# Encoder layer with convolution, banded attention and a sixteen-expert feed-forward

A Trainium2 kernel in raw Bass, and a series of changes to it. Each change is traced through the code, then its result is given.

The kernel computes a convolution branch and a banded attention branch, mixes them, normalises the rows and sends them through a routed feed-forward with sixteen experts. The matmul operands of `mm3` are split into a high and a low part, and it adds three products in PSUM. The expert part walks over tiles of 128 routed rows: Pool gathers the rows and accumulates results into `acc_dram` by indirect DMA, Tensor transposes and multiplies, Scalar makes the high parts, and low parts come from subtractions. The first three tiles are unrolled, and the rest run in `Fori(3, MAX_TILES)` under `If(i < total)`. Counting semaphores such as `tx_done`, `gu_hi`, `dn_done`, `y_ok` and `y_out` order the engines, and a last pass over `xf` applies the final normalisation.

## The inputs

The reference program's inputs, by name, type and shape:

~~~text
x: float32 [1, 1024, 1024]
w_in: float32 [1, 1024, 4608]
b_in: float32 [1, 4608]
w_dw: float32 [1, 31, 512]
b_dw: float32 [1, 512]
ln_conv_g: float32 [1, 512]
ln_conv_b: float32 [1, 512]
w_conv_out: float32 [1, 512, 1024]
rel_bias: float32 [1, 8, 513]
w_attn_out: float32 [1, 512, 1024]
w_o: float32 [1, 1024, 1024]
b_o: float32 [1, 1024]
ln1_g: float32 [1, 1024]
ln1_b: float32 [1, 1024]
w_router: float32 [1024, 16]
b_router: float32 [16]
w_gate_up: float32 [1, 16, 1024, 1024]
w_down: float32 [1, 16, 512, 1024]
ln2_g: float32 [1, 1024]
ln2_b: float32 [1, 1024]
~~~

## The kernel

This version passes the check below. Parts that the changes do not touch are left out, as marked.

~~~python
import numpy as np
import concourse.bass as bass
from concourse import mybir
from contextlib import ExitStack
F32 = mybir.dt.float32
F32R = mybir.dt.float32r
I32 = mybir.dt.int32
U32 = mybir.dt.uint32
ALU = mybir.AluOpType
ACT = mybir.ActivationFunctionType
AX = mybir.AxisListType
P = 128
D = 1024
SEQ = 1024
KC = D // P
TT = SEQ // P
HALF = 512
DC = 512
CB = DC // P
CW = 31
PAD = CW - 1
HEADS, HD = 8, 64
PAIRS = HEADS // 2
BANDT = 5
BANDW = BANDT * P
SCALE = HD ** -0.5
NE, NGRP, EPG = 16, 4, 4
FF = 512
FC = FF // P
MAX_TILES = NE + (2 * SEQ - 1) // P
TAB = 32
WROWS = KC + FC
ALPHA = 2.0 ** 0.25
EPS = 1e-5
MASKED = -1e30
RING, RAWS = 4, 2
N_GLU = 2 * CB
N_SEG = 2 + 2 * 2
N_ATT = 2 * N_SEG
FIRST_OUT = N_GLU + N_ATT
FIRST_WO = FIRST_OUT + 3 * KC
N_BLOCKS = FIRST_WO + KC
# ... lines 43 to 54 left out
C_ID, C_TRI, C_IOTA, C_TOK, C_THR, C_UPTO, C_BEFORE, C_EARLIER = 0, 128, 256, 384, 392, 400, 656, 720
C_WIDTH = 736
C_SPARE = C_THR + 7
C_REST = C_WIDTH - C_TRI
# ... lines 59 to 70 left out
def encoder_layer(nc, xT, x, wblk, b_in, dw, dwb, lncg, lncb, relb, b_o, ln1_g, ln1_b,
                  w_r, b_r, wexp, ln2_g, ln2_b, consts, out):
    x1_dram = nc.dram_tensor("x1_rows", (SEQ, D), F32, kind="Internal").ap()
    acc_dram = nc.dram_tensor("acc_rows", (SEQ + P, D), F32, kind="Internal").ap()
    ctx = ExitStack()
    with ctx:
        ARENA = 207 * 1024 + 512
        arena = ctx.enter_context(nc.sbuf_tensor("arena", [P, ARENA], mybir.dt.uint8))
        base = nc.sbuf_base - ARENA
        KB = 1024
        def at(name, shape, dt, kb):
            size = int(np.prod(shape[1:])) * 4
            assert kb * KB + size <= ARENA, name
            return nc.alloc_sbuf_tensor_at(name, shape, dt, offset=base + int(kb * KB))
# ... lines 85 to 149 left out
        def tiny(name, shape, dt=F32):
            nonlocal small
            t = at(name, shape, dt, small)
            small += -(-int(np.prod(shape[1:])) * 4 // 32) * 32 / KB
            return t
# ... lines 155 to 180 left out
        ps = ctx.enter_context(nc.psum_tensor("ps", [P, 8, HALF], F32))
        psf = ps[:, :, :].rearrange("p b n -> p (b n)")
        def sem(name):
            return ctx.enter_context(nc.semaphore(name))
# ... lines 185 to 213 left out
        def blk(n):
            return n + 1 - sum(2 for s in range(2) if n > N_GLU + N_SEG * s)
        def wait_used(eng, n):
            s, r = divmod(n - N_GLU, N_SEG)
            if 0 <= s < 2 and r < 2:
                eng.wait_ge(v_done, TT * (s + 1))
            elif n >= FIRST_WO:
                eng.wait_ge(wo_done, TT)
            else:
                eng.wait_ge(blk_used, blk(n))
        def tiles_of(c):
            return max(0, c - BANDT + 1), min(c, BANDT - 1) + 1
        def chunks(c):
            return (tiles_of(c)[1] + 1) // 2
        def chunks_before(n):
            return sum(chunks(i % TT) for i in range(n))
        def chunk(n, j):
            w = min(2, tiles_of(n % TT)[1] - 2 * j)
            return 4 + j, 2 * P * w, w
        moe_parts = moe(nc, sem, locals())
        with nc.Block() as block:
            @block.sync
            def _(sp):
                def load_block(n):
                    if n >= RAWS:
                        sp.wait_ge(w_lo, n - RAWS + 1)
                    sp.dma_start(raw[:, n % RAWS], wblk[n]).then_inc(raw_in[n % RAWS], 16)
                def load_bias(b):
                    if b:
                        sp.wait_ge(s_max, 2 * TT * b)
                    sp.dma_start(bias[:], relb[b]).then_inc(bias_in, 16)
# ... lines 245 to 284 left out
            def _(pool):
# ... lines 286 to 289 left out
                def split_block(n):
                    own = n - FIRST_WO - RING
                    hi, lo = (wh2[:, own], wl2[:, own]) if own >= 0 else (wh[:, n % RING], wl[:, n % RING])
                    pool.wait_ge(raw_in[n % RAWS], 16 * (n // RAWS + 1))
                    if own >= 0:
                        wait_used(pool, FIRST_WO - 1)
                    elif n >= RING:
                        wait_used(pool, n - RING)
                    pool.tensor_scalar(hi, raw[:, n % RAWS], 1.0, 1.0, ALU.mult, ALU.mult).then_inc(w_hi, 1)
                    pool.wait_ge(w_hi, n + 1)
                    pool.tensor_tensor(lo, raw[:, n % RAWS], hi, ALU.subtract).then_inc(w_lo, 1)
                def conv_taps(j, k0, k1):
                    pool.wait_ge(u_ready, j + 1)
# ... lines 303 to 327 left out
            def _(pe):
                def mm3(o, a_h, a_l, b_h, b_l, first, last):
                    pe.matmul(o, a_h, b_h, start=first, stop=False)
                    pe.matmul(o, a_h, b_l, start=False, stop=False)
                    return pe.matmul(o, a_l, b_h, start=False, stop=last)
                def weights_left(n, bank):
                    pe.wait_ge(w_lo, n + 1)
                    s = n % RING
                    for k in range(KC):
                        if n == 0:
                            pe.wait_ge(x_lo, k + 1)
                        for h in range(2):
                            c = slice(HALF * h, HALF * h + HALF)
                            last = mm3(ps[:, bank + h, :], wh[:, s, k], wl[:, s, k], xh[:, k, c], xl[:, k, c],
                                       k == 0, k == KC - 1)
                    return last
# ... lines 344 to 366 left out
                def project_qk(b):
# ... lines 368 to 370 left out
                    for i in range(2):
                        pe.wait_ge(w_lo, n + i + 1)
                        r = (n + i) % RING
                        for h in range(2):
                            c = slice(HALF * h, HALF * h + HALF)
                            for k in range(KC):
                                last = mm3(ps[:, 2 * i + h, :], wh[:, r, k], wl[:, r, k], xh[:, k, c], xl[:, k, c],
                                           k == 0, k == KC - 1)
                            last.then_inc(blk_used if h else qk_half, 1)
                def scores(n, h):
                    b, c = divmod(n, TT)
# ... lines 382 to 414 left out
                def channel_mean(bank, src, j):
                    for h in range(2):
                        last = pe.matmul(ps[:, bank + h, :], ones_c, src[:, HALF * h:HALF * h + HALF],
                                         start=j == 0, stop=j == CB - 1)
                    return last
# ... lines 420 to 453 left out
                for j in range(KC):
# ... lines 455 to 468 left out
                    for h in range(2):
                        if j:
                            pe.wait_ge(mix2, 2 * j - 1 + h)
                        for bank, hi, lo, k0 in ((6, ah, al, CB), (4, uoh, uol, 0)):
                            c = slice(HALF * h, HALF * h + HALF)
                            for k in range(CB):
                                if j + h == 0 and bank == 4:
                                    pe.wait_ge(uo_lo, k + 1)
                                last = mm3(ps[:, bank + h, :], wh[:, s, k0 + k], wl[:, s, k0 + k],
                                           hi[:, k, c], lo[:, k, c], k == 0, k == CB - 1)
                        last.then_inc(blk_used if h else o_half, 1)
                pe.wait_ge(mixed, 2 * KC)
                for g in range(2):
# ... lines 482 to 513 left out
                def exponentials(n):
                    nt = tiles_of(n % TT)[1]
                    for h in range(2):
                        act.wait_ge(s_nmx, 2 * n + h + 1)
                        act.activation(pr[n % 2][:, h, 0:nt * P], pr[n % 2][:, h, 0:nt * P], ACT.Exp, scale=SCALE,
                                       bias=nmx[:, h:h + 1], accum_out=rs[:, h:h + 1]).then_inc(exp_done, 1)
                def probabilities(n):
                    nt = tiles_of(n % TT)[1]
                    act.wait_ge(p_inv, 2 * n + 2)
                    act.activation(pr[n % 2][:, 1, 0:nt * P], pr[n % 2][:, 1, 0:nt * P], ACT.Copy,
                                   scale=rinv[:, 1:2]).then_inc(p_ready1, 1)
                def values_out(n):
                    b, c = divmod(n, TT)
                    act.wait_ge(pv_done, n + 1)
                    if n == TT * (PAIRS - 1):
                        act.wait_ge(conv_p, CW)
                    for h in range(2):
                        r = slice(HD * h, HD * h + HD)
                        act.activation(attn[r, b, P * c:P * c + P], ps[r, 7, P * h:P * h + P],
                                       ACT.Identity, bias=b_in_t[r, 16 + b:17 + b]).then_inc(o_done, 1)
# ... lines 534 to 544 left out
                def transposed_hi(n):
                    for j in range(chunks(n % TT)):
                        bank, cols, w = chunk(n, j)
                        act.wait_ge(t_done, chunks_before(n) + j + 1)
                        if n and j == 0:
                            act.wait_ge(pv_done, n)
                        act.activation(pth[:, 2 * j:2 * j + w].rearrange("p t h q -> p (t h q)"), ps[:, bank, 0:cols],
                                       ACT.Copy).then_inc(pt_hi, 1)
# ... lines 553 to 623 left out
            def _(dve):
                for k in range(KC):
                    dve.wait_ge(x_hi, k + 1)
                    dve.tensor_tensor(xl[:, k, :], xraw[:, k, :], xh[:, k, :], ALU.subtract).then_inc(x_lo, 1)
                dve.wait_ge(init_p, 3)
                dve.wait_ge(par_in, 96)
                def glu(j):
                    dve.wait_ge(sig_ready, j + 1)
                    a = 4 * (j % 2)
                    dve.scalar_tensor_tensor(out=u[:, j, PAD:], in0=psf[:, HALF * a:HALF * a + SEQ],
                                             scalar=b_in_t[:, j:j + 1], in1=sig[:, j % 2, :],
                                             op0=ALU.add, op1=ALU.mult).then_inc(u_ready, 1)
                def conv_taps(j, k0, k1):
                    dve.wait_ge(u_ready, j + 1)
                    for k in range(k0, k1):
                        tap, w = u[:, j, k:k + SEQ], dw_t[:, j, k:k + 1]
                        if k == 0:
                            dve.tensor_scalar(cv[:, j, :], tap, w, cpar[:, 0, j:j + 1], ALU.mult, ALU.add).then_inc(conv_d, 1)
                        else:
                            dve.wait_ge(conv_d, CW * j + k)
                            dve.scalar_tensor_tensor(out=cv[:, j, :], in0=tap, scalar=w, in1=cv[:, j, :],
                                                     op0=ALU.mult, op1=ALU.add).then_inc(conv_d, 1)
# ... lines 646 to 652 left out
                def maxima(n):
                    nt = tiles_of(n % TT)[1]
                    for h in range(2):
# ... lines 656 to 662 left out
                        dve.wait_ge(s_max, m + 1)
                        dve.tensor_scalar(nmx[:, h:h + 1], mx[:, h:h + 1], -SCALE, None, ALU.mult).then_inc(s_nmx, 1)
                def probabilities(n):
                    nt = tiles_of(n % TT)[1]
                    for h in range(2):
                        m = 2 * n + h
                        dve.wait_ge(exp_done, m + 1)
                        dve.reciprocal(rinv[:, h:h + 1], rs[:, h:h + 1]).then_inc(p_inv, 1)
                        if h == 0:
                            dve.wait_ge(p_inv, m + 1)
                            dve.tensor_scalar(pr[n % 2][:, h, 0:nt * P], pr[n % 2][:, h, 0:nt * P], rinv[:, h:h + 1], None,
                                              ALU.mult).then_inc(p_ready0, 1)
                def transposed_lo(n):
                    for j in range(chunks(n % TT)):
                        bank, cols, w = chunk(n, j)
                        dve.wait_ge(pt_hi, chunks_before(n) + j + 1)
                        dve.tensor_tensor(ptl[:, 2 * j:2 * j + w].rearrange("p t h q -> p (t h q)"), ps[:, bank, 0:cols],
                                          pth[:, 2 * j:2 * j + w].rearrange("p t h q -> p (t h q)"),
                                          ALU.subtract).then_inc(pt_lo, 1)
                def qk_low(b):
                    if b == 0:
                        conv_taps(1, 24, CW)
                    conv_taps(2, 9 * b - 5 if b else 0, 9 * b + 4)
                    dve.wait_ge(bias_in, 16 * (b + 1))
                    dve.tensor_scalar(bias[:], bias[:], 1.0 / SCALE, None, ALU.mult).then_inc(bias_ok, 1)
                    dve.wait_ge(bias_ok, 3 * b + 1)
                    dve.memset(bias[0:HD, :, BANDW - HD:BANDW], MASKED).then_inc(bias_ok, 1)
                    dve.memset(bias[HD:P, :, 0:HD], MASKED).then_inc(bias_ok, 1)
                    for i, (hi, lo) in enumerate(((qh, ql), (kh, kl))):
                        col = 8 + 4 * i + b
                        for h in range(2):
                            c = slice(HALF * h, HALF * h + HALF)
                            dve.wait_ge(qk_hi, 4 * b + 2 * i + h + 1)
                            dve.scalar_tensor_tensor(out=lo[:, c], in0=ps[:, 2 * i + h, :],
                                                     scalar=b_in_t[:, col:col + 1], in1=hi[:, c],
                                                     op0=ALU.add, op1=ALU.subtract).then_inc(qk_lo, 1)
                    dve.wait_ge(bias_ok, 3 * b + 3)
                for s in range(2):
                    for t in range(TT):
                        i = TT * s + t
                        dve.wait_ge(v_hi, i + 1)
                        dve.tensor_tensor(vl[:, t, :], ps[:, 4 + t % 4, 0:2 * P], vh[:, t, :], ALU.subtract).then_inc(v_lo, 1)
                        if s == 0:
                            conv_taps(1, 8 + 2 * t, 10 + 2 * t)
# ... lines 707 to 722 left out
                for j in range(CB):
                    if j == 0:
                        dve.wait_ge(mean_done, 1)
                    dve.tensor_tensor(cv[:, j, :], cv[:, j, :], psf[:, 2 * HALF:4 * HALF], ALU.subtract).then_inc(cent, 1)
                for b in range(PAIRS):
                    dve.wait_ge(a_hi, b + 1)
                    if b == 0:
                        dve.wait_ge(pv_done, TT * PAIRS)
                    dve.tensor_tensor(al[:, b, :], attn[:, b, :], ah[:, b, :], ALU.subtract).then_inc(a_lo, 1)
                dve.wait_ge(std_done, 1)
                dve.reciprocal(rstdc[:], act_u[0][:]).then_inc(rstd_ok, 1)
# ... lines 734 to 737 left out
                for j in range(CB):
                    dve.wait_ge(uo_hi, j + 1)
                    dve.tensor_tensor(uol[:, j, :], act_u[j % 2][:], uoh[:, j, :], ALU.subtract).then_inc(uo_lo, 1)
                dve.wait_ge(a_lo, PAIRS)
                for j in range(KC):
                    dst = mixa if j < 4 else mixb
                    for h in range(2):
# ... lines 745 to 747 left out
                        if h:
                            dve.wait_ge(blk_used, blk(FIRST_OUT + 3 * j + 2))
                        else:
                            dve.wait_ge(o_half, j + 1)
                        dve.tensor_tensor(dst[:, j % 4, c], sgc[:], ps[:, 4 + h, :], ALU.mult).then_inc(mix1, 1)
# ... lines 753 to 756 left out
                for j in range(KC):
                    src = mixa if j < 4 else mixb
                    dve.wait_ge(m_hi, j + 1)
                    dve.tensor_tensor(ml[:, j, :], src[:, j % 4, :], mh[:, j, :], ALU.subtract).then_inc(m_lo, 1)
                def finish_row(t):
                    for h in range(2):
# ... lines 763 to 766 left out
                    dve.scalar_tensor_tensor(out=x1[:, t, :], in0=x1[:, t, :], scalar=mv[:, t, 0:1], in1=g1_b[:],
                                             op0=ALU.subtract, op1=ALU.mult).then_inc(ln_g, 1)
                    dve.wait_ge(sd_ok, t + 1)
                    dve.reciprocal(rstd[:, t:t + 1], rstd[:, t:t + 1]).then_inc(rst_ok, 1)
# ... lines 771 to 774 left out
                def residual(t):
                    dve.wait_ge(xres_in[t], 16)
                    dve.scalar_tensor_tensor(out=x1[:, t, :], in0=x1[:, t, :], scalar=ALPHA, in1=bo_b[:],
                                             op0=ALU.mult, op1=ALU.add).then_inc(xres_ok, 1)
# ... lines 779 to 782 left out
                        i = TT * g + t
                        c = slice(HALF * g, HALF * g + HALF)
                        if g == 0 and t + 1 < TT:
                            residual(t + 1)
                        dve.wait_ge(wo_done, i + 1)
                        if g == 0:
                            dve.wait_ge(xres_ok, t + 1)
                        dve.tensor_tensor(x1[:, t, c], x1[:, t, c], ps[:, i % 4, :], ALU.add).then_inc(wo_add, 1)
                        if g:
                            dve.wait_ge(wo_add, i + 1)
                            finish_row(t)
                moe_parts["vector"](dve)
    return nc
T_E, T_PAR, T_NEXT, T_SPLIT_DN, T_SPLIT_GU = range(5)
POOL_G = (1, 3, 5)
def moe(nc, sem, m):
    (x1, x1t, hot_a, hot_b, wr_t, ones, rt, big, gu_h, gu_l, gu_raw, dn_h, dn_l, dn_raw, xg, xgh, xgl, hb, hbh, hbl, ys,
     xf, g2_b, b2_b, cst, eps2, st6, mv, rstd, nmr, wgt, ids_i, id_now, to_i, to_now, w_slot, tab, cum_i, ends_i, rows_i, br_b,
     ps, psf, ident) = (m[k] for k in (
         "x1 x1t hot_a hot_b wr_t ones rt big gu_h gu_l gu_raw dn_h dn_l dn_raw xg xgh xgl hb hbh hbl ys "
         "xf g2_b b2_b cst eps2 st6 mv rstd nmr wgt ids_i id_now to_i to_now w_slot tab cum_i ends_i rows_i br_b "
         "ps psf ident").split())
    wexp, ln2_g, ln2_b, out, x1_dram, acc_dram = (m[k] for k in "wexp ln2_g ln2_b out x1_dram acc_dram".split())
    wr_in, wo_done, x1_ok, x1_out, acc_out, xres_ok = (m[k] for k in "wr_in wo_done x1_ok x1_out acc_out xres_ok".split())
    gu_in = [sem(f"gu_in{j}") for j in range(4)]; dn_in = sem("dn_in")
    gu_hi = sem("gu_hi"); gu_lo = sem("gu_lo")
    dn_hi = sem("dn_hi"); dn_lo = sem("dn_lo")
    xt_r = sem("xt_r"); xt_rc = sem("xt_rc"); lg_done = sem("lg_done")
    rchain = sem("rchain"); r_exp = sem("r_exp"); r_exp_in = sem("r_exp_in")
    m_ready = sem("m_ready"); pos_done = sem("pos_done"); hot = sem("hot"); ids_done = sem("ids_done")
    tables = sem("tables"); ids_ok = sem("ids_ok")
    idc = sem("idc"); toc = sem("toc"); to_set = sem("to_set"); slots_ok = sem("slots_ok"); id_set = sem("id_set"); gath = sem("gath")
    tx_done = sem("tx_done"); tx_hi = sem("tx_hi"); tx_lo = sem("tx_lo"); gu_rows = sem("gu_rows")
    silu_ok = sem("silu_ok"); h_ok = sem("h_ok")
    th_done = sem("th_done"); th_hi = sem("th_hi"); th_lo = sem("th_lo"); dn_done = sem("dn_done")
    y_ok = sem("y_ok"); y_out = sem("y_out")
    ln2_in = sem("ln2_in"); xf_in = [sem(f"xf_in{i}") for i in range(TT)]
    f_gp = sem("f_gp"); f_st = sem("f_st"); f_mv = sem("f_mv"); f_sd = sem("f_sd")
    f_rs = sem("f_rs"); f_nm = sem("f_nm"); f_ln = sem("f_ln"); f_g = sem("f_g"); f_ok = sem("f_ok"); f_out = sem("f_out")
    def const(c, n):
        return cst[:, c - C_TRI:c - C_TRI + n]
    tri, iota, tok, thr, spare = const(C_TRI, P), const(C_IOTA, P), const(C_TOK, TT), const(C_THR, 7), const(C_SPARE, 1)
    upto = const(C_UPTO, NE * NE).rearrange("p (a b) -> p a b", b=NE)
    before = const(C_BEFORE, TT * TT).rearrange("p (a b) -> p a b", b=TT)
    earlier = const(C_EARLIER, 16).rearrange("p (a b) -> p a b", b=4)
    by_te = lambda a: a.rearrange("p (t e) -> p t e", e=NE)
    by_g = lambda a: a.rearrange("p (g e) -> p g e", e=EPG)
    prob, t1, both, rk, pick0, pick1, pos, tot = (rt[:, i, :] for i in range(8))
    picks = (pick0, pick1)
    s8 = rt[:, 8, :].rearrange("p (i n) -> p i n", n=16)
    s32 = rt[:, 9, :].rearrange("p (i n) -> p i n", n=32)
    def load(eng, row, i):
        return eng.value_load(tab[0:1, row, bass.ds(i, 1)], min_val=0, max_val=NE - 1 if row == T_E else 1)
    def ends(eng):
        total = eng.value_load(cum_i[0:1, NE - 1:NE], min_val=NE, max_val=MAX_TILES)
        end2 = eng.value_load(ends_i[0:1, 0:1], min_val=NE - 2, max_val=MAX_TILES - 2)
        end1 = eng.value_load(ends_i[0:1, 1:2], min_val=NE - 1, max_val=MAX_TILES - 1)
        return total, end2, end1
    def when(eng, row, i, static, then):
        if static is not None:
            if static:
                then()
            return
        flag = load(eng, row, i)
        with eng.If(flag > 0):
            then()
        eng.nop()
    def split_gu(i):
        return True if isinstance(i, int) and i == 0 else None
    def split_dn(i):
        return {0: False, 1: True}.get(i) if isinstance(i, int) else None
    def load_gu(sp, e, par, rows_before=None):
        for j in range(4):
            if e:
                sp.wait_ge(gu_in[j], 16 * e)
            if rows_before is not None:
                sp.wait_ge(gu_rows, rows_before + (j + 1))
            sp.dma_start(gu_raw[:, par, 2 * j:2 * j + 2, :], wexp[e][:, 2 * j:2 * j + 2, :]).then_inc(gu_in[j], 16)
    def load_dn(sp, e):
        sp.dma_start(dn_raw[:], wexp[e][:, KC:WROWS, :]).then_inc(dn_in, 16)
    def sync_part(sp):
        sp.wait_ge(wo_done, 2 * TT)
        load_gu(sp, 1, 1)
        sp.wait_ge(lg_done, TT)
        sp.wait_ge(x1_out, 16 * TT)
        load_dn(sp, 0)
        sp.wait_ge(ids_done, 2)
        sp.wait_ge(tables, 1)
        for e in range(1, NE):
            if e + 1 < NE:
                load_gu(sp, e + 1, (e + 1) % 2,
                        sp.value_load(rows_i[0:1, e - 1:e], min_val=0, max_val=4 * MAX_TILES - 4))
            sp.wait_ge(dn_lo, FC * e)
            load_dn(sp, e)
        total = sp.value_load(cum_i[0:1, NE - 1:NE], min_val=NE, max_val=MAX_TILES)
        sp.wait_ge(gu_rows, 4 * total)
        sp.dma_start(g2_b[:], ln2_g.partition_broadcast(P)).then_inc(ln2_in, 16)
        sp.dma_start(b2_b[:], ln2_b.partition_broadcast(P)).then_inc(ln2_in, 16)
        sp.wait_ge(y_out, total * 16)
        for t in range(TT):
            sp.dma_start(xf[:, t, :], acc_dram[P * t:P * t + P, :]).then_inc(xf_in[t], 16)
        for t in range(TT):
            sp.wait_ge(f_ok, t + 1)
            sp.dma_start(out[P * t:P * t + P, :], xf[:, t, :]).then_inc(f_out, 16)
        sp.wait_ge(f_out, 16 * TT)
    def gu_low(eng, e, par):
        for k in range(KC):
            eng.wait_ge(gu_hi, e * KC + (k + 1))
            eng.tensor_tensor(gu_l[:, par, k, :], gu_raw[:, par, k, :], gu_h[:, par, k, :], ALU.subtract).then_inc(gu_lo, 1)
    def pool_part(pool):
        gu_low(pool, 0, 0)
        pool.wait_ge(ids_ok, 1)
        pool.wait_ge(x1_out, 16 * TT)
        pool.wait_ge(acc_out, 16 * TT)
        pool.wait_ge(xt_r, TT)
        def gather(i):
            pool.tensor_copy(id_now[:], ids_i[:, i:i + 1] if isinstance(i, int) else ids_i[:, bass.ds(i, 1)]).then_inc(idc, 1)
            pool.wait_ge(idc, i + 1)
            pool.sem_inc(id_set, 1)
            pool.indirect_dma_start(out=xg[:], out_offset=None, in_=x1_dram,
                                    in_offset=bass.IndirectOffsetOnAxis(ap=id_now[:, 0:1], axis=0)).then_inc(gath, 16)
        def store(i):
            if not (isinstance(i, int) and i == 0):
                pool.wait_ge(y_out, i * 16)
            pool.tensor_copy(to_now[:], to_i[:, i:i + 1] if isinstance(i, int) else to_i[:, bass.ds(i, 1)]).then_inc(toc, 1)
            pool.wait_ge(toc, i + 1)
            pool.wait_ge(y_ok, i + 1)
            pool.sem_inc(to_set, 1)
            pool.indirect_dma_start(out=acc_dram, out_offset=bass.IndirectOffsetOnAxis(ap=to_now[:, 0:1], axis=0),
                                    in_=ys[:], in_offset=None, compute_op=ALU.add).then_inc(y_out, 16)
        def step(i, has_store=True):
            pool.wait_ge(tx_done, i + 1)
            gather(i + 1)
            if has_store:
                store(i - 2)
        pool.wait_ge(slots_ok, 1)
        gather(0)
        total, end2, end1 = ends(pool)
        step(0, False)
        step(1, False)
        step(2)
        with pool.Fori(3, MAX_TILES) as i:
            with pool.If(i < total):
                step(i)
            pool.nop()
        store(end2)
        store(end1)
        pool.wait_ge(y_out, end1 * 16 + 16)
        pool.sem_inc(id_set, 1)
        pool.wait_ge(gath, total * 16 + 16)
        pool.sem_inc(id_set, 1)
        pool.wait_ge(ln2_in, 32)
        for t in range(TT - 1):
            if t in POOL_G:
                pool.wait_ge(f_ln, t + 1)
                pool.tensor_tensor(xf[:, t, :], xf[:, t, :], g2_b[:], ALU.mult).then_inc(f_gp, 1)
                pool.wait_ge(f_gp, POOL_G.index(t) + 1)
            else:
                pool.wait_ge(f_g, t + 1 - sum(r < t for r in POOL_G))
            pool.tensor_tensor(xf[:, t, :], xf[:, t, :], b2_b[:], ALU.add).then_inc(f_ok, 1)
    def transpose_x1(pe, t):
        pe.wait_ge(x1_ok, t + 1)
        if t:
            pe.wait_ge(xt_rc, t)
        for k in range(KC):
            last = pe.transpose(psf[:, 4 * HALF + P * k:4 * HALF + P * k + P], x1[:, t, P * k:P * k + P], ident)
        last.then_inc(xt_r, 1)
    def logits(pe, t):
        pe.wait_ge(xt_rc, t + 1)
        if t == 0:
            pe.wait_ge(wr_in, 48)
        for k in range(KC):
            last = pe.matmul(ps[:, 6, NE * t:NE * t + NE], x1t[:, k, :], wr_t[:, k, :], start=k == 0, stop=k == KC - 1)
        last.then_inc(lg_done, 1)
    def mm3(pe, o, a_h, a_l, b_h, b_l, first, last):
        pe.matmul(o, a_h, b_h, start=first, stop=False)
        pe.matmul(o, a_h, b_l, start=False, stop=False)
        return pe.matmul(o, a_l, b_h, start=False, stop=last)
    def tensor_part(pe):
        pe.wait_ge(m_ready, 1)
# ... lines 963 to 968 left out
                                 stop=c == 1 and t == TT - 1)
            last.then_inc(ids_done, 1)
        pe.wait_ge(tables, 1)
        total, end2, end1 = ends(pe)
        def transpose_x(i):
            pe.wait_ge(gath, i * 16 + 16)
            if not (isinstance(i, int) and i == 0):
                pe.wait_ge(tx_lo, i)
            for k in range(KC):
                last = pe.transpose(psf[:, P * k:P * k + P], xg[:, P * k:P * k + P], ident)
            last.then_inc(tx_done, 1)
        def up(i):
            e, par = load(pe, T_E, i), load(pe, T_PAR, i)
            pe.wait_ge(tx_lo, i + 1)
            for k in range(KC):
                pe.wait_ge(gu_lo, e * KC + (k + 1))
                for h in range(2):
                    c = slice(HALF * h, HALF * h + HALF)
                    last = mm3(pe, ps[:, 2 + h, :], xgh[:, P * k:P * k + P], xgl[:, P * k:P * k + P],
                               gu_h[:, bass.ds(par, 1), k, c], gu_l[:, bass.ds(par, 1), k, c], k == 0, k == KC - 1)
                if k % 2:
                    last.then_inc(gu_rows, 1)
        def transpose_h(i):
            pe.wait_ge(h_ok, i + 1)
            if not (isinstance(i, int) and i == 0):
                pe.wait_ge(th_lo, i)
            for k in range(FC):
                last = pe.transpose(ps[:, 4, P * k:P * k + P], hb[:, P * k:P * k + P], ident)
            last.then_inc(th_done, 1)
        def down(i):
            e = load(pe, T_E, i)
            pe.wait_ge(th_lo, i + 1)
            pe.wait_ge(dn_lo, e * FC + FC)
            if not (isinstance(i, int) and i == 0):
                pe.wait_ge(y_ok, i)
            for k in range(FC):
                for h in range(2):
                    c = slice(HALF * h, HALF * h + HALF)
                    last = mm3(pe, ps[:, 6 + h, :], hbh[:, P * k:P * k + P], hbl[:, P * k:P * k + P],
                               dn_h[:, k, c], dn_l[:, k, c], k == 0, k == FC - 1)
            last.then_inc(dn_done, 1)
        transpose_x(0)
        up(0)
        transpose_x(1)
        transpose_h(0)
        up(1)
        transpose_x(2)
        down(0)
        transpose_h(1)
        up(2)
        with pe.Fori(3, MAX_TILES) as i:
            with pe.If(i < total):
                transpose_x(i)
                down(i - 2)
# ... lines 1023 to 1028 left out
    def copy_x1t(act, t):
        act.wait_ge(xt_r, t + 1)
        if t:
            act.wait_ge(lg_done, t)
        act.activation(x1t[:, :, :].rearrange("p k c -> p (k c)"), psf[:, 4 * HALF:6 * HALF], ACT.Copy).then_inc(xt_rc, 1)
    def scalar_part(act):
        act.wait_ge(r_exp_in, 1)
        act.activation(prob, prob, ACT.Exp).then_inc(r_exp, 1)
        def gu_high(e, par, rows):
            for k in rows:
                act.wait_ge(gu_in[k // 2], e * 16 + 16)
                act.activation(gu_h[:, par, k, :], gu_raw[:, par, k, :], ACT.Copy).then_inc(gu_hi, 1)
        act.wait_ge(wo_done, 2 * TT)
        gu_high(0, 0, range(KC))
        gu_high(1, 1, range(KC))
        act.wait_ge(tables, 1)
        total, end2, end1 = ends(act)
        def x_t(i):
            act.wait_ge(tx_done, i + 1)
            if not (isinstance(i, int) and i == 0):
                act.wait_ge(gu_rows, 4 * i)
            act.activation(xgh[:], psf[:, 0:SEQ], ACT.Copy).then_inc(tx_hi, 1)
        def down_rows(i, first=False, before=None):
            e = 0 if first else load(act, T_E, i - 1)
            act.wait_ge(dn_in, e * 16 + 16)
            if not first:
                act.wait_ge(dn_done, i - 1 if before is None else before)
            for k in range(FC):
                act.activation(dn_h[:, k, :], dn_raw[:, k, :], ACT.Copy).then_inc(dn_hi, 1)
        def h_t(i):
            act.wait_ge(th_done, i + 1)
            if not (isinstance(i, int) and i == 0):
                act.wait_ge(dn_done, i)
            act.activation(hbh[:], ps[:, 4, :], ACT.Copy).then_inc(th_hi, 1)
        def gate_rows(i, rows):
            e, par = load(act, T_E, i), load(act, T_NEXT, i)
            gu_high(e + 1, bass.ds(par, 1), rows)
        def silu(i):
            act.wait_ge(gu_rows, 4 * i + 4)
            if not (isinstance(i, int) and i == 0):
                act.wait_ge(th_done, i)
            act.activation(hb[:], ps[:, 2, :], ACT.Silu).then_inc(silu_ok, 1)
        def step(i):
            first = isinstance(i, int) and i == 0
            x_t(i)
            when(act, T_SPLIT_DN, i, split_dn(i), lambda: down_rows(i, isinstance(i, int) and i == 1))
            if not first:
                h_t(i - 1)
            if not first:
                when(act, T_SPLIT_GU, i, split_gu(i), lambda: gate_rows(i, range(KC)))
            silu(i)
# ... lines 1080 to 1087 left out
        for t in range(TT):
            act.wait_ge(f_mv, t + 1)
            act.activation(rstd[:, t:t + 1], mv[:, t, 1:2], ACT.Sqrt, bias=eps2[:]).then_inc(f_sd, 1)
            act.wait_ge(f_nm, t + 1)
            act.activation(xf[:, t, :], xf[:, t, :], ACT.Identity, scale=rstd[:, t:t + 1],
                           bias=nmr[:, t:t + 1]).then_inc(f_ln, 1)
    def vector_part(dve):
        count = [0]
        V = nc.vector
        def link(ins):
            count[0] += 1
            ins.then_inc(rchain, 1)
            dve.wait_ge(rchain, count[0])
        def over(a, n, m):
            return a.unsqueeze(2).broadcast_to([P, n, m])
        def rank(dst, src, n, a4, b4):
            v = by_g(src)
            me, other = v.unsqueeze(3).broadcast_to([P, n, EPG, EPG]), v.unsqueeze(2).broadcast_to([P, n, EPG, EPG])
            a = a4.rearrange("p (g a b) -> p g a b", a=EPG, b=EPG)
            b = b4.rearrange("p (g a b) -> p g a b", a=EPG, b=EPG)
            link(V.tensor_tensor(a, other, me, ALU.is_gt))
            link(V.tensor_tensor(b, other, me, ALU.is_equal))
            link(V.tensor_tensor(b, b, earlier.unsqueeze(1).broadcast_to([P, n, EPG, EPG]), ALU.mult))
            link(V.tensor_tensor(a, a, b, ALU.add))
            link(V.reduce_sum(by_g(dst), a, AX.X))
# ... lines 1113 to 1118 left out
        link(V.reduce_max(top, by_te(p), AX.X))
        V.tensor_tensor(by_te(p), by_te(p), over(top, TT, NE), ALU.subtract).then_inc(r_exp_in, 1)
        dve.wait_ge(r_exp, 1)
        link(V.reduce_sum(top, by_te(p), AX.X))
# ... lines 1123 to 1148 left out
        link(V.reduce_sum(nt, cmp7, AX.X))
        link(V.tensor_scalar(nt, nt, 1.0, None, ALU.add))
        ee = big[:, 0:NE * NE].rearrange("p (a b) -> p a b", b=NE)
        link(V.tensor_tensor(ee, upto, nt.unsqueeze(1).broadcast_to([P, NE, NE]), ALU.mult))
        link(V.reduce_sum(cum, ee, AX.X))
        link(V.tensor_tensor(base, cum, nt, ALU.subtract))
        before_e = before.unsqueeze(2).broadcast_to([P, TT, NE, TT])
        tet = big[:, :].rearrange("p (t e u) -> p t e u", e=NE, u=TT)
# ... lines 1157 to 1181 left out
        link(V.reduce_sum(et, ie, AX.X))
        link(V.tensor_scalar(et, et, float(NE - 1), None, ALU.min))
        link(V.tensor_copy(tab[:, T_E, :], et))
        link(V.tensor_scalar(tab[:, T_PAR, :], tab[:, T_E, :], 1, None, ALU.bitwise_and))
        link(V.tensor_scalar(tab[:, T_NEXT, :], tab[:, T_PAR, :], -1.0, 1.0, ALU.mult, ALU.add))
        link(V.memset(fst[:, 0:1], 1.0))
        link(V.tensor_tensor(fst[:, 1:TAB], et[:, 1:TAB], et[:, 0:TAB - 1], ALU.is_gt))
        link(V.memset(tab[:, T_SPLIT_DN, 0:1], 0))
        link(V.tensor_copy(tab[:, T_SPLIT_DN, 1:TAB], fst[:, 0:TAB - 1]))
        link(V.scalar_tensor_tensor(out=tab[:, T_SPLIT_GU, :], in0=et, scalar=NE - 1.5, in1=fst, op0=ALU.is_lt, op1=ALU.mult))
        link(V.tensor_scalar(rows_i[:], cum, -1.0, 4.0, ALU.add, ALU.mult))
        link(V.tensor_scalar(ends_i[:, 0:1], cum[:, NE - 1:NE], -2.0, None, ALU.add))
        link(V.tensor_scalar(ends_i[:, 1:2], cum[:, NE - 1:NE], -1.0, None, ALU.add))
        V.tensor_copy(cum_i[:], cum).then_inc(tables, 1)
        dve.wait_ge(ids_done, 2)
        V.tensor_scalar(ids_i[:], ps[:, 5, 0:TAB], -1.0, 0.0, ALU.add, ALU.max).then_inc(ids_ok, 1)
        link(V.tensor_copy(w_slot[:], ps[:, 5, TAB:2 * TAB]))
        link(V.tensor_scalar(et, ps[:, 5, 0:TAB], 0.5, spare, ALU.is_lt, ALU.mult))
        V.scalar_tensor_tensor(out=to_i[:], in0=ps[:, 5, 0:TAB], scalar=-1.0, in1=et, op0=ALU.add, op1=ALU.add).then_inc(slots_ok, 1)
        dve.wait_ge(tables, 1)
        total, end2, end1 = ends(dve)
        def x_t(i):
            dve.wait_ge(tx_hi, i + 1)
            dve.tensor_tensor(xgl[:], psf[:, 0:SEQ], xgh[:], ALU.subtract).then_inc(tx_lo, 1)
        def down_rows(i, first=False):
            e = 0 if first else load(dve, T_E, i - 1)
            for k in range(FC):
                dve.wait_ge(dn_hi, e * FC + (k + 1))
                dve.tensor_tensor(dn_l[:, k, :], dn_raw[:, k, :], dn_h[:, k, :], ALU.subtract).then_inc(dn_lo, 1)
        def h_t(i):
            dve.wait_ge(th_hi, i + 1)
            dve.tensor_tensor(hbl[:], ps[:, 4, :], hbh[:], ALU.subtract).then_inc(th_lo, 1)
        def gate_rows(i, first=False):
            e, par = (0, 1) if first else (load(dve, T_E, i), load(dve, T_NEXT, i))
            gu_low(dve, e + 1, par if first else bass.ds(par, 1))
        def gate(i):
            dve.wait_ge(silu_ok, i + 1)
            dve.tensor_tensor(hb[:], hb[:], ps[:, 3, :], ALU.mult).then_inc(h_ok, 1)
        def y(i):
            dve.wait_ge(dn_done, i + 1)
            if isinstance(i, int) and i == 0:
                dve.wait_ge(slots_ok, 1)
            else:
                dve.wait_ge(y_out, i * 16)
            w = w_slot[:, i:i + 1] if isinstance(i, int) else w_slot[:, bass.ds(i, 1)]
            dve.tensor_scalar(ys[:], psf[:, 6 * HALF:8 * HALF], w, None, ALU.mult).then_inc(y_ok, 1)
        def step(i):
            static = isinstance(i, int)
            x_t(i)
            when(dve, T_SPLIT_DN, i, split_dn(i), lambda: down_rows(i, static and i == 1))
            if not (static and i < 2):
                y(i - 2)
            if not (static and i == 0):
                h_t(i - 1)
            when(dve, T_SPLIT_GU, i, split_gu(i), lambda: gate_rows(i, static and i == 0))
            gate(i)
        for i in range(3):
            step(i)
        with dve.Fori(3, MAX_TILES) as i:
            with dve.If(i < total):
                step(i)
            dve.nop()
        when(dve, T_SPLIT_DN, total, None, lambda: down_rows(total))
        y(end2)
        h_t(end1)
        y(end1)
        def statistics(t):
            dve.wait_ge(xf_in[t], 16)
            if t:
                dve.wait_ge(f_mv, t)
            for h in range(2):
                dve.bn_stats(st6[:, h, :], xf[:, t, HALF * h:HALF * h + HALF]).then_inc(f_st, 1)
            dve.wait_ge(f_st, 2 * t + 2)
            dve.bn_aggr(mv[:, t, :], st6[:]).then_inc(f_mv, 1)
        def normalise(t):
            dve.wait_ge(f_sd, t + 1)
            dve.reciprocal(rstd[:, t:t + 1], rstd[:, t:t + 1]).then_inc(f_rs, 1)
            dve.wait_ge(f_rs, t + 1)
            dve.scalar_tensor_tensor(out=nmr[:, t:t + 1], in0=mv[:, t, 0:1], scalar=-1.0, in1=rstd[:, t:t + 1],
                                     op0=ALU.mult, op1=ALU.mult).then_inc(f_nm, 1)
        def scale_row(t):
            dve.wait_ge(f_ln, t + 1)
            dve.tensor_tensor(xf[:, t, :], xf[:, t, :], g2_b[:], ALU.mult).then_inc(f_g, 1)
        dve.wait_ge(ln2_in, 32)
        for t in range(TT + 2):
            if t < TT:
                statistics(t)
            if 1 <= t <= TT:
                normalise(t - 1)
            if t >= 2 and t - 2 not in POOL_G:
                scale_row(t - 2)
        dve.wait_ge(f_g, TT - len(POOL_G))
        dve.wait_ge(f_ok, TT - 1)
        dve.tensor_tensor(xf[:, TT - 1, :], xf[:, TT - 1, :], b2_b[:], ALU.add).then_inc(f_ok, 1)
    return {"load_expert_0": lambda sp: load_gu(sp, 0, 0), "sync": sync_part, "gpsimd": pool_part, "tensor": tensor_part,
            "transpose_x1": transpose_x1, "logits": logits, "scalar": scalar_part, "copy_x1t": copy_x1t,
            "vector": vector_part}
def laid_out(x, w_in, b_in, w_dw, b_dw, ln_conv_g, ln_conv_b, w_conv_out, rel_bias, w_attn_out, w_o, b_o,
# ... lines 1280 to 1284 left out
    blocks = w_all.reshape(KC, P, -1, P).transpose(2, 1, 0, 3)[block_columns()]
    rel = np.clip(np.arange(P)[:, None] - np.arange(BANDW)[None, :] + 512, -256, 256) + 256
    band = np.asarray(rel_bias)[0][:, rel]
    wexp = np.concatenate([np.asarray(w_gate_up)[0].reshape(NE, KC, P, 2 * FF), np.asarray(w_down)[0].reshape(NE, FC, P, D)], 1)
    col = lambda a, n: con(np.asarray(a)[0].reshape(n, P).T)
    return {
        "xT": con(x.T.reshape(KC, P, SEQ)), "x": con(x), "wblk": con(blocks), "b_in": col(b_in, 36),
# ... lines 1292 to 1299 left out
def kernel(**inputs):
    import concourse.bacc as bacc
    from concourse.bass_utils import run_bass_kernel_spmd
    nc = bacc.Bacc("TRN2", target_bir_lowering=False, num_devices=1)
    arrays = {f"in_{k}": v for k, v in laid_out(**inputs).items()}
    args = [nc.dram_tensor(n, a.shape, F32, kind="ExternalInput").ap() for n, a in arrays.items()]
    out = nc.dram_tensor("out_rows", (SEQ, D), F32, kind="ExternalOutput").ap()
    encoder_layer(nc, *args, out)
    r = run_bass_kernel_spmd(nc, [arrays], core_ids=[0])
    return r.results[0]["out_rows"].reshape(1, SEQ, D)
~~~

## The check

Each version is built for the chip and then run in the instruction-level simulator with its race detector on. The run must end, and the outputs must be finite and agree with the reference within bounds. A version can fail by a data race (a PSUM bank conflict among them), a semaphore race, a deadlock, NaN or inf, wrong values, a read of memory that it has not written, or a refusal by the build. The simulator fills memory that was never written with NaN and refuses most reads of bytes that still belong to an earlier tile.

## Change 1, to the kernel above

This one passes the check and is taken as given; a later change starts from it.

~~~diff
--- before.py
+++ after.py
@@ -795,6 +795,7 @@
     return nc
 T_E, T_PAR, T_NEXT, T_SPLIT_DN, T_SPLIT_GU = range(5)
 POOL_G = (1, 3, 5)
+POOL_GU, POOL_DN = (2, 5, 7), (1, 3)
 def moe(nc, sem, m):
     (x1, x1t, hot_a, hot_b, wr_t, ones, rt, big, gu_h, gu_l, gu_raw, dn_h, dn_l, dn_raw, xg, xgh, xgl, hb, hbh, hbl, ys,
      xf, g2_b, b2_b, cst, eps2, st6, mv, rstd, nmr, wgt, ids_i, id_now, to_i, to_now, w_slot, tab, cum_i, ends_i, rows_i, br_b,
~~~

## Change 2, on top of change 1

~~~diff
--- before.py
+++ after.py
@@ -806,8 +806,8 @@
     wexp, ln2_g, ln2_b, out, x1_dram, acc_dram = (m[k] for k in "wexp ln2_g ln2_b out x1_dram acc_dram".split())
     wr_in, wo_done, x1_ok, x1_out, acc_out, xres_ok = (m[k] for k in "wr_in wo_done x1_ok x1_out acc_out xres_ok".split())
     gu_in = [sem(f"gu_in{j}") for j in range(4)]; dn_in = sem("dn_in")
-    gu_hi = sem("gu_hi"); gu_lo = sem("gu_lo")
-    dn_hi = sem("dn_hi"); dn_lo = sem("dn_lo")
+    gu_hi = sem("gu_hi"); gu_lo_d = sem("gu_lo_d"); gu_lo_p = sem("gu_lo_p")
+    dn_hi = sem("dn_hi"); dn_lo_d = sem("dn_lo_d"); dn_lo_p = sem("dn_lo_p")
     xt_r = sem("xt_r"); xt_rc = sem("xt_rc"); lg_done = sem("lg_done")
     rchain = sem("rchain"); r_exp = sem("r_exp"); r_exp_in = sem("r_exp_in")
     m_ready = sem("m_ready"); pos_done = sem("pos_done"); hot = sem("hot"); ids_done = sem("ids_done")
@@ -873,7 +873,8 @@
             if e + 1 < NE:
                 load_gu(sp, e + 1, (e + 1) % 2,
                         sp.value_load(rows_i[0:1, e - 1:e], min_val=0, max_val=4 * MAX_TILES - 4))
-            sp.wait_ge(dn_lo, FC * e)
+            sp.wait_ge(dn_lo_d, 2 * e)
+            sp.wait_ge(dn_lo_p, 2 * e)
             load_dn(sp, e)
         total = sp.value_load(cum_i[0:1, NE - 1:NE], min_val=NE, max_val=MAX_TILES)
         sp.wait_ge(gu_rows, 4 * total)
@@ -886,12 +887,17 @@
             sp.wait_ge(f_ok, t + 1)
             sp.dma_start(out[P * t:P * t + P, :], xf[:, t, :]).then_inc(f_out, 16)
         sp.wait_ge(f_out, 16 * TT)
-    def gu_low(eng, e, par):
+    def dn_low(eng, e, rows, done):
+        for k in rows:
+            eng.wait_ge(dn_hi, e * 4 + (k + 1))
+            eng.tensor_tensor(dn_l[:, k, :], dn_raw[:, k, :], dn_h[:, k, :], ALU.subtract).then_inc(done, 1)
+    def gu_low(eng, e, par, rows, done):
+        for k in rows:
+            eng.wait_ge(gu_hi, e * 8 + (k + 1))
+            eng.tensor_tensor(gu_l[:, par, k, :], gu_raw[:, par, k, :], gu_h[:, par, k, :], ALU.subtract).then_inc(done, 1)
+    def pool_part(pool):
         for k in range(KC):
-            eng.wait_ge(gu_hi, e * KC + (k + 1))
-            eng.tensor_tensor(gu_l[:, par, k, :], gu_raw[:, par, k, :], gu_h[:, par, k, :], ALU.subtract).then_inc(gu_lo, 1)
-    def pool_part(pool):
-        gu_low(pool, 0, 0)
+            gu_low(pool, 0, 0, (k,), gu_lo_p if k in POOL_GU else gu_lo_d)
         pool.wait_ge(ids_ok, 1)
         pool.wait_ge(x1_out, 16 * TT)
         pool.wait_ge(acc_out, 16 * TT)
@@ -911,11 +917,20 @@
             pool.sem_inc(to_set, 1)
             pool.indirect_dma_start(out=acc_dram, out_offset=bass.IndirectOffsetOnAxis(ap=to_now[:, 0:1], axis=0),
                                     in_=ys[:], in_offset=None, compute_op=ALU.add).then_inc(y_out, 16)
+        def down_rows(i, first=False):
+            e = 0 if first else load(pool, T_E, i - 1)
+            dn_low(pool, e, POOL_DN, dn_lo_p)
+        def gate_rows(i, rows, first=False):
+            e, par = (0, 1) if first else (load(pool, T_E, i), load(pool, T_NEXT, i))
+            gu_low(pool, e + 1, par if first else bass.ds(par, 1), rows, gu_lo_p)
         def step(i, has_store=True):
             pool.wait_ge(tx_done, i + 1)
             gather(i + 1)
+            first = isinstance(i, int) and i == 0
+            when(pool, T_SPLIT_DN, i, split_dn(i), lambda: down_rows(i, isinstance(i, int) and i == 1))
             if has_store:
                 store(i - 2)
+            when(pool, T_SPLIT_GU, i, split_gu(i), lambda: gate_rows(i, POOL_GU, first))
         pool.wait_ge(slots_ok, 1)
         gather(0)
         total, end2, end1 = ends(pool)
@@ -926,6 +941,7 @@
             with pool.If(i < total):
                 step(i)
             pool.nop()
+        when(pool, T_SPLIT_DN, total, None, lambda: down_rows(total))
         store(end2)
         store(end1)
         pool.wait_ge(y_out, end1 * 16 + 16)
@@ -982,7 +998,10 @@
             e, par = load(pe, T_E, i), load(pe, T_PAR, i)
             pe.wait_ge(tx_lo, i + 1)
             for k in range(KC):
-                pe.wait_ge(gu_lo, e * KC + (k + 1))
+                if k in POOL_GU:
+                    pe.wait_ge(gu_lo_p, e * len(POOL_GU) + (POOL_GU.index(k) + 1))
+                else:
+                    pe.wait_ge(gu_lo_d, e * (KC - len(POOL_GU)) + (k - sum(r < k for r in POOL_GU) + 1))
                 for h in range(2):
                     c = slice(HALF * h, HALF * h + HALF)
                     last = mm3(pe, ps[:, 2 + h, :], xgh[:, P * k:P * k + P], xgl[:, P * k:P * k + P],
@@ -999,7 +1018,8 @@
         def down(i):
             e = load(pe, T_E, i)
             pe.wait_ge(th_lo, i + 1)
-            pe.wait_ge(dn_lo, e * FC + FC)
+            pe.wait_ge(dn_lo_d, e * 2 + 2)
+            pe.wait_ge(dn_lo_p, e * 2 + 2)
             if not (isinstance(i, int) and i == 0):
                 pe.wait_ge(y_ok, i)
             for k in range(FC):
@@ -1199,6 +1219,8 @@
         link(V.tensor_copy(w_slot[:], ps[:, 5, TAB:2 * TAB]))
         link(V.tensor_scalar(et, ps[:, 5, 0:TAB], 0.5, spare, ALU.is_lt, ALU.mult))
         V.scalar_tensor_tensor(out=to_i[:], in0=ps[:, 5, 0:TAB], scalar=-1.0, in1=et, op0=ALU.add, op1=ALU.add).then_inc(slots_ok, 1)
+        mine_gu = [k for k in range(KC) if k not in POOL_GU]
+        mine_dn = [k for k in range(FC) if k not in POOL_DN]
         dve.wait_ge(tables, 1)
         total, end2, end1 = ends(dve)
         def x_t(i):
@@ -1206,15 +1228,13 @@
             dve.tensor_tensor(xgl[:], psf[:, 0:SEQ], xgh[:], ALU.subtract).then_inc(tx_lo, 1)
         def down_rows(i, first=False):
             e = 0 if first else load(dve, T_E, i - 1)
-            for k in range(FC):
-                dve.wait_ge(dn_hi, e * FC + (k + 1))
-                dve.tensor_tensor(dn_l[:, k, :], dn_raw[:, k, :], dn_h[:, k, :], ALU.subtract).then_inc(dn_lo, 1)
+            dn_low(dve, e, mine_dn, dn_lo_d)
         def h_t(i):
             dve.wait_ge(th_hi, i + 1)
             dve.tensor_tensor(hbl[:], ps[:, 4, :], hbh[:], ALU.subtract).then_inc(th_lo, 1)
-        def gate_rows(i, first=False):
+        def gate_rows(i, rows, first=False):
             e, par = (0, 1) if first else (load(dve, T_E, i), load(dve, T_NEXT, i))
-            gu_low(dve, e + 1, par if first else bass.ds(par, 1))
+            gu_low(dve, e + 1, par if first else bass.ds(par, 1), rows, gu_lo_d)
         def gate(i):
             dve.wait_ge(silu_ok, i + 1)
             dve.tensor_tensor(hb[:], hb[:], ps[:, 3, :], ALU.mult).then_inc(h_ok, 1)
@@ -1234,7 +1254,7 @@
                 y(i - 2)
             if not (static and i == 0):
                 h_t(i - 1)
-            when(dve, T_SPLIT_GU, i, split_gu(i), lambda: gate_rows(i, static and i == 0))
+            when(dve, T_SPLIT_GU, i, split_gu(i), lambda: gate_rows(i, mine_gu, static and i == 0))
             gate(i)
         for i in range(3):
             step(i)
~~~

The change divides the low-part subtractions of `gu_l` and `dn_l` between Pool and Vector and gives each share its own semaphore. Two things are to be checked: whether Pool's expert-0 increments of `gu_lo_d` all precede Vector's first, so that each count in `up` names its row, and whether Pool's `gu_hi` and `dn_hi` waits in `step` can always be met without a later `gather` or `store`.

Pool subtracts all eight rows of expert 0 first, adding 5 to `gu_lo_d` (rows 0, 1, 3, 4, 6) and 3 to `gu_lo_p` (rows 2, 5, 7). Vector's first `gu_lo_d` increment follows `x_t(0)`, which needs `tx_hi`, so `tx_done`, so `gath` from `gather(0)`. Pool issues that DMA after its `idc` wait. The Trainium skill's GPSIMD page states that a Q7 core starts an instruction after finishing its share of the previous one, and that completion needs all eight cores. So `idc` puts the subtractions first, and each count in `up` names its row.

In `step(i)`, from i = 2 on, the `dn_hi` wait needs `dn_done` at i-1 from `down(i - 2)`, which Tensor issues right after the `transpose_x(i)` that Pool has already awaited. Besides low parts of older steps, that needs `y_ok` at i-2, so `y(i - 3)`, so `store(i - 4)`, issued in `step(i - 2)`. `dn_in` needs splits of older steps and `up(i - 2)`. The `gu_hi` wait rests on `down(i - 2)`, `gate(i - 1)` and `up(i - 1)`. A later `store` serves `y(i - 1)` onward and a later `gather` serves `transpose_x(i + 2)` onward, so no circle forms.

Verdict: it passes the check.

Result: the version passed the check.

## Change 3, on top of change 2

~~~diff
--- before.py
+++ after.py
@@ -1268,8 +1268,6 @@
         y(end1)
         def statistics(t):
             dve.wait_ge(xf_in[t], 16)
-            if t:
-                dve.wait_ge(f_mv, t)
             for h in range(2):
                 dve.bn_stats(st6[:, h, :], xf[:, t, HALF * h:HALF * h + HALF]).then_inc(f_st, 1)
             dve.wait_ge(f_st, 2 * t + 2)
~~~

The change removes the wait on `f_mv` that stood before the `bn_stats` pair of every row but the first in `statistics`. Two things are to be checked: whether `bn_aggr` of row t-1 has finished reading `st6` before `bn_stats` of row t writes it, and whether `f_st` at `2 * t + 2` means that both halves of `st6` hold row t.

`st6` carries no index in `t`, so every row shares it: two `bn_stats` write its halves and `bn_aggr` reads it whole. In the closing loop `statistics(1)` directly follows `statistics(0)`, because `normalise` first runs at `t` = 1, after `statistics`. Between row 0's `bn_aggr` and row 1's first `bn_stats` only `dve.wait_ge(xf_in[t], 16)` remains, and it counts a load of `xf`. Row 0's `f_st` wait stands before `bn_aggr` and covers the writes, not the read. The end of that read is signalled by `f_mv`, which Vector no longer awaits. The Trainium skill's VectorE page says the flush between two ops is no data-visibility fence, so queue order is not a substitute. The write to `st6` is unordered against the read.

Each `bn_stats` adds one to `f_st`, two per row, so rows 0 to t give exactly `2 * t + 2`, and the full count needs both halves of row t. That place holds. The data race lies in the reuse of `st6`, first at row 1.

Verdict: it fails with a data race.

Result: the version failed with a data race.

~~~text
RaceCondition: Single-core race (core 0)
WRITE(st6_124) without proper synchronization with prior op READ(st6_124) which is DVE instruction #933, but this WRITE is only synchronized with DVE instructions through #932.
Prior Instruction I-10575 : DVE BNStatsAggregate wait:S[f_st]>=2 out=[dt.float32@mv_125_set:[[16, 128], [1, 2]]] in=[dt.float32@st6_124_set:[[12, 128], [1, 12]]]  update:S[f_mv]++1
Current Instruction I-10577 : DVE BNStats wait:S[xf_in1]>=16 out=[dt.float32@st6_124_set:[[12, 128], [1, 6]]] in=[dt.float32@xf_112_set+1024:[[8192, 128], [1, 512]]]  update:S[f_st]++1
~~~

## Change 4, on top of change 2

~~~diff
--- before.py
+++ after.py
@@ -909,8 +909,6 @@
             pool.indirect_dma_start(out=xg[:], out_offset=None, in_=x1_dram,
                                     in_offset=bass.IndirectOffsetOnAxis(ap=id_now[:, 0:1], axis=0)).then_inc(gath, 16)
         def store(i):
-            if not (isinstance(i, int) and i == 0):
-                pool.wait_ge(y_out, i * 16)
             pool.tensor_copy(to_now[:], to_i[:, i:i + 1] if isinstance(i, int) else to_i[:, bass.ds(i, 1)]).then_inc(toc, 1)
             pool.wait_ge(toc, i + 1)
             pool.wait_ge(y_ok, i + 1)
~~~

The change removes from `store` the wait on `y_out` that preceded the copy into `to_now`. Two things are to be checked: whether the accumulating DMA of tile i-1 has landed in `acc_dram` before that of tile i starts, and whether the DMA of tile i-1 has finished reading its offsets from `to_now` before `tensor_copy` writes those of tile i.

Each accumulating DMA adds 16 to `y_out`, and for every tile but the first Vector's `y(i)` runs `dve.wait_ge(y_out, i * 16)` before it writes `ys` and raises `y_ok`. `store` keeps `pool.wait_ge(y_ok, i + 1)` ahead of its DMA. So tile i's DMA starts only after tile i-1's has landed in `acc_dram`; that place holds through Vector.

`to_now` is one buffer without a slot index, and `tensor_copy` writes it above the `y_ok` wait, so that chain does not cover the copy. `step(2)` issues `store(0)`, whose DMA reads `to_now`. The first `Fori` trip, `step(3)`, then waits for `tx_done` at 4, which rests on `tx_lo` at 3, set by Vector's `x_t(2)` before its `y(0)`. The `idc` wait tells of Pool's own copies, not of a DMA still in flight, and the conditional splits rest at most on `y_ok` at 1, which precedes the DMA.

Pool awaits nothing that needs `y_out` at 16 before `store(1)` copies. The offsets are an operand of the DMA, and the Trainium skill's DMA page names the completion semaphore as the ordering that a kernel author has, so offsets still being read may be overwritten: a data race on `to_now`.

Verdict: it fails with a data race.

Result: the version failed with a data race.

~~~text
RaceCondition: Single-core race (core 0)
WRITE(to_now_132) without proper synchronization with prior op READ(to_now_132) that updates y_out to 16, but this WRITE only waited on y_out >= 0.
Prior Instruction I-1436 :  PL DMACopy out=[dt.float32@acc_rows_set:[[1024, 1152], [1, 1024]]] in=[dt.float32@ys_111_set:[[1024, 128], [1, 1024]], dt.int32@to_now_132_set:[[1, 128], [1, 1]], R[Pool_last_index_1434]] queue=qPoolDynamic mode=Copy oob_is_err=True cce_op=AluOpType.add single_packet=False ant_dge_precooked=False  update:S[y_out]+=16
Current Instruction I-1578 :  PL TensorCopy out=[dt.int32@to_now_132_set:[[1, 128], [1, 1]]] in=[dt.int32@to_i_131_set:R[Pool_tmp_1583][[32, 128], [1, 1]]]  update:S[toc]++1
~~~
